# A change to a kernel

A Trainium2 kernel in Tile. Each change is traced through the code before it is run; then its result is given, and at the end why.

## The inputs

From the reference program:

~~~python
D_MODEL = 1024
BATCH = 1
SEQ = 1024
DEPTH = 2
RG_WIDTH = D_MODEL // 2
RG_BLOCKS = 8
RG_BLOCK = RG_WIDTH // RG_BLOCKS
CONV_WIDTH = 4
RG_C = 8.0
GLA_HEADS = 4
GLA_VDIM = D_MODEL // 2
GLA_KDIM = GLA_VDIM // 2
GLA_HK = GLA_KDIM // GLA_HEADS
GLA_HV = GLA_VDIM // GLA_HEADS
GLA_LOWRANK = 16
GLA_GATE_TAU = 16.0
GLA_CHUNK = 64
EVEN_IN = 2 * RG_WIDTH + 2 * GLA_KDIM + 2 * GLA_VDIM + GLA_LOWRANK
MIX_WIDTH = RG_WIDTH + GLA_VDIM
FOX_HEADS = 16
FOX_HD = D_MODEL // FOX_HEADS
FOX_BLOCK = 128
ODD_IN = 4 * D_MODEL + FOX_HEADS
D_FF = 4 * D_MODEL
N_EVEN = (DEPTH + 1) // 2
N_ODD = DEPTH // 2
ALPHA = (2 * DEPTH) ** 0.25
BETA = (8 * DEPTH) ** -0.25
LN_EPS = 1e-5
RMS_EPS = 1e-6
DEPTH_2 = 1
D_MIX = D_MODEL
D_A = D_MIX // 2
D_B = D_MIX - D_A
HEADS_A = 4
HEAD_DIM_A = D_A // HEADS_A
HEADS_B = 8
CHUNK = 128
CONV_B_WIDTH = 31
D_FF_2 = 2816
CONV_F_WIDTH = 3
D_IN = 2 * D_A + 2 * D_B
DEEPNORM_ALPHA = (2.0 * DEPTH_2) ** 0.25
_first_inputs = second_inputs
def setup_inputs(seed=0):
    out = dict(first_inputs(seed))
    for name, value in second_inputs(seed + 1).items():
        if name != "x":
            out[name + "_2"] = value
    return out
def setup_inputs(seed=0):
    import zlib
    import numpy as np
    out = dict(_drawn_inputs(seed))
    spreads = {}
    factors = {'ev_conv_b': 2.803,
     'ev_rg_ba': 44.453,
     'ev_rg_bx': 31.743,
     'ev_gla_w_up': 2.748,
     'ev_gla_b_up': 8.0,
     'ev_gla_norm_g': 6.141,
     'od_b_f': 32.28,
     'od_q_norm_g': 8.0,
     'od_k_norm_g': 8.0,
     'mlp_b1': 3.722,
     'mlp_b2': 2.675,
     'ln1_g_2': 2.69}
    for name, (base, spread) in spreads.items():
        noise = np.random.default_rng([zlib.crc32(name.encode()), seed]).standard_normal(out[name].shape)
        drawn = base * np.exp(spread * noise) if base else spread * noise
        out[name] = __import__('jax').numpy.asarray(drawn.astype(out[name].dtype))
    for name, factor in factors.items():
        out[name] = (out[name] * factor).astype(out[name].dtype)
    return out
~~~

## The kernel

This version passes the check below. Parts that the changes do not touch are left out, as marked.

~~~python
from contextlib import ExitStack
import numpy as np
import concourse.bass as bass
import concourse.tile as tile
from concourse import mybir
from concourse._compat import with_exitstack
F32 = mybir.dt.float32
F32R = mybir.dt.float32r
I32 = mybir.dt.int32
AF = mybir.ActivationFunctionType
ALU = mybir.AluOpType
AX = mybir.AxisListType
ALPHA = 4.0 ** 0.25
ALPHA2 = 2.0 ** 0.25
LN_EPS = 1e-5
RMS_EPS = 1e-6
RSQ = float(0x5F3759DF - (1 << 22) - 2 ** 31)
def _unit_index():
    idx = {}
    def add(name, n):
        for i in range(n):
            idx[name, i] = len(idx)
# ... lines 23 to 38 left out
_UNITS = _unit_index()
_COLS = [
# ... lines 41 to 46 left out
_COFF = {}
_NC = 0
# ... lines 49 to 51 left out
_ROWS = ["lng0", "lng1", "lng2", "lng3", "lnb0", "lnb1", "lnb2", "lnb3", "b2_0", "b2_1",
         "adag0", "adag1", "adag2", "adag3", "bout", "ln1g", "ln1b", "ln2g", "ln2b",
         "binv", "bsp"]
_ROFF = {n: i for i, n in enumerate(_ROWS)}
def _layout(inp):
    a = {k: np.asarray(v) for k, v in inp.items()}
    f = np.float32
    def fm(w):
        n = w.shape[1] // 128
        return w.reshape(8, 128, n, 128).transpose(2, 1, 0, 3).reshape(n, 128, 1024)
    def tm(w):
        n = w.shape[1] // 256
        return w.reshape(2, 4, 128, n, 256).transpose(3, 0, 2, 1, 4).reshape(2 * n, 128, 1024)
    def rw(w):
        return w.reshape(-1, 128, 1024)
    def cl(v):
        return v.reshape(-1, 128).T
# ... lines 69 to 107 left out
    def r5(v):
        return np.concatenate([v.reshape(-1), z512])
    rows = np.stack([lng[0], lng[1], lng[2], lng[3], lnb[0], lnb[1], lnb[2], lnb[3],
                     a["mlp_b2"][0], a["mlp_b2"][1]] + [adab[s, 2048:] for s in range(4)] +
                    [a["b_out_2"], a["ln1_g_2"], a["ln1_b_2"], a["ln2_g_2"], a["ln2_b_2"],
                     r5(a["b_in_2"][512:1024]), r5(a["b_spatial_2"])])
    small_fm = np.stack([ew[:, 2560:2576].reshape(8, 128, 16).transpose(1, 0, 2).reshape(128, 128),
                         ow[:, 4096:4112].reshape(8, 128, 16).transpose(1, 0, 2).reshape(128, 128)])
    rgw = np.stack([a["ev_rg_wa"][0], a["ev_rg_wx"][0]])
    return {
        "x": a["x"][0], "wts": wts, "ada": ada, "adag": adag, "cols": colv, "rows": rows,
        "sfm": small_fm, "rgw": rgw, "wup": a["ev_gla_w_up"][0], "wsp": a["w_spatial_2"],
    }
_CONV_STEP = 3
_EVEN_ORDER = [("v", 0), ("g", 0), ("x", 0), ("x", 1), ("y", 0), ("v", 1),
               ("y", 1), ("g", 1), ("x", 2), ("x", 3)]
_LATE = 3
_FOX_RATE = 1.12
_FIN_POOL = ((0, 0), (0, 1), (2, 0), (2, 1), (4, 0), (4, 1), (5, 0), (5, 1), (7, 0))
_FOX_ORDER = [('v', 0), ('q', 1), ('q', 2), ('g', 1), ('q', 3), ('v', 1), ('g', 2), ('g', 3), ('q', 4),
               ('g', 4), ('v', 2), ('q', 5), ('q', 6), ('g', 5), ('v', 3), ('q', 7), ('g', 6), ('g', 7)]
_ORDER = ["x", "wts", "ada", "adag", "cols", "rows", "sfm", "rgw", "wup", "wsp"]
class _Weights:
    def __init__(self, k, plan):
        self.k, self.plan = k, plan
        self.nd = self.ns = self.ng = 0
        self.look = 3
        self.stage, self.done, self.gated = {}, {}, set()
        self.written = set()
    def load(self, upto, force=False):
        k = self.k
        while self.nd < min(upto, len(self.plan), self.ns + self.look):
            u = self.plan[self.nd]
            if "src" in u and not force and u["mix"] not in self.written:
                return
            if u.get("direct"):
                self.nd += 1
                continue
            t = k.s4.tile([128, 1024], F32, tag="st", name="st")
            assert "key" in u or u["mix"] in self.written
            src = k.w_ap[_UNITS[u["key"]]] if "key" in u else u["src"]()
            k.nc.sync.dma_start(out=t, in_=src)
            self.stage[self.nd] = t
            self.nd += 1
            self.gate(self.nd - 2)
    def gate(self, i):
        u = self.plan[i] if i in self.stage else {}
        if "gate" in u and u["gate"]() is not None and i not in self.gated:
            st = self.stage[i]
            self.k.nc.gpsimd.tensor_tensor(out=st, in0=st, in1=u["gate"](), op=ALU.mult)
            self.gated.add(i)
    def split(self, upto, soft=False, lo=None):
        k, nc = self.k, self.k.nc
        while self.ns < min(upto, len(self.plan)):
# ... lines 162 to 175 left out
            else:
                d = k.w8.tile([128, 2, 1024], F32R, tag="w8", name="wu")
# ... lines 178 to 183 left out
    def get(self, key=None, n=1, ahead=1):
        i = self.ng
        if key is not None:
            assert self.plan[i].get("key") == key, (self.plan[i], key)
        self.ng += n
        self.split(i + n)
        self.split(i + n + ahead, True)
        r = [self.done.pop(j) for j in range(i, i + n)]
        return r[0] if n == 1 else r
class _K:
    pass
class _Pe:
    def __init__(self, eng):
        self.eng, self.cost = eng, 0.0
    def matmul(self, out, lhsT, rhs, **kw):
        n = int(np.prod(out.shape[1:]))
        self.cost += max(n, 256) / 2370.0 if rhs.dtype == F32R else max(n, 128) / 600.0
        return self.eng.matmul(out=out, lhsT=lhsT, rhs=rhs, **kw)
    def transpose(self, *a):
        self.cost += 0.11
        return self.eng.transpose(*a)
@with_exitstack
def tile_net(ctx: ExitStack, tc: tile.TileContext, x, wts, ada, adag, cols, rows, sfm, rgw, wup, wsp, out):
    nc = tc.nc
    k = _K()
    k.nc, k.tc, k.w_ap = nc, tc, wts
    PS = bass.MemoryType.PSUM
    cst = ctx.enter_context(tc.tile_pool(name="cst", bufs=1))
    sm = ctx.enter_context(tc.tile_pool(name="sm", bufs=4))
    b32 = ctx.enter_context(tc.tile_pool(name="b32", bufs=3))
    k.w8 = w8 = ctx.enter_context(tc.tile_pool(name="w8", bufs=9))
    k.s4 = s4 = ctx.enter_context(tc.tile_pool(name="s4", bufs=3))
    t4 = ctx.enter_context(tc.tile_pool(name="t4", bufs=5))
    psp = ctx.enter_context(tc.tile_pool(name="psp", bufs=3, space=PS))
    pbp = ctx.enter_context(tc.tile_pool(name="pbp", bufs=2, space=PS))
    drm = ctx.enter_context(tc.tile_pool(name="drm", bufs=1, space=bass.MemoryType.DRAM))
    act, dve, pool, pe = nc.scalar, nc.vector, nc.gpsimd, _Pe(nc.tensor)
    def T4(name="t"):
        return t4.tile([128, 1024], F32, tag="t4", name=name)
    def W8(name="w", shape=(128, 2, 1024), dt=F32R):
        return w8.tile(list(shape), dt, tag="w8", name=name)
    def B32(name, shape, dt):
        return b32.tile(list(shape), dt, tag="b32", name=name)
    def PSUM(name="ps"):
        return psp.tile([128, 1024], F32, tag="ps", name=name)
    def PB(name="pb"):
        return pbp.tile([128, 512], F32, tag="pb", name=name)
    def tt(o, a, b, op, eng=None):
        (eng or dve).tensor_tensor(out=o, in0=a, in1=b, op=op)
    def stt(o, a, s, b, op0, op1, eng=None):
        (eng or dve).scalar_tensor_tensor(out=o, in0=a, scalar=s, in1=b, op0=op0, op1=op1)
    def ts(o, a, s1, s2, op0, op1=None, eng=None):
        if op1 is None:
            (eng or dve).tensor_scalar(out=o, in0=a, scalar1=s1, scalar2=None, op0=op0)
        else:
            (eng or dve).tensor_scalar(out=o, in0=a, scalar1=s1, scalar2=s2, op0=op0, op1=op1)
    MUL, ADD, SUB = ALU.mult, ALU.add, ALU.subtract
    d_gate = drm.tile([4, 1024], F32, name="d_gate")
    d_z = [drm.tile([1024, 1024], F32, name=f"d_z{i}") for i in range(2)]
    d_mix = [drm.tile([8, 128, 1024], F32, name=f"d_mix{i}") for i in range(3)]
    d_f = drm.tile([16, 4, 1024], F32, name="d_f")
    col = cst.tile([128, _NC], F32, name="col")
    ident = cst.tile([128, 128], F32, name="ident")
    ones = cst.tile([128, 128], F32, name="ones")
    mod = cst.tile([128, 4, 2, 8], F32, name="mod")
    gb = cst.tile([128, 5, 2, 8], F32, name="gb")
    sc = cst.tile([128, 8], F32, name="sc")
    lsl = cst.tile([128, 4], F32, name="lsl")
    hb = cst.tile([128, 8], F32, name="hb")
    epsc = cst.tile([128, 2], F32, name="epsc")
    idmask = cst.tile([128, 2, 128], F32R, name="idmask")
    gqk = cst.tile([128, 2], F32, name="gqk")
    mrow = cst.tile([128, 2, 8, 4], F32, name="mrow")
    def C(name, i=0, n=1):
        o = _COFF[name] + i
        return col[:, o:o + n]
    def row_bc(dst, name, n=1024):
        r = _ROFF[name]
        pool.dma_start(out=dst, in_=rows[r:r + 1, 0:n].to_broadcast([128, n]))
    def smt(n, name, dt=F32):
        if n > 8:
            return sm.tile([128, 16], dt, tag="smb", bufs=6, name=name)[:, 0:n]
        return sm.tile([128, 8], dt, tag="sms", bufs=16, name=name)[:, 0:n]
# ... lines 267 to 271 left out
        for _ in range(3):
# ... lines 273 to 279 left out
    gate_row = {}
    mixw = {}
    st = _K()
    st.direct = {}
    plan = []
    def W(name, *ii):
        for i in ii:
            plan.append({"key": (name, i)})
    def part(layer, units, name, p, gate, direct=()):
        def dst(j):
            def f():
                kk = (layer, p)
                if kk not in mixw:
                    mixw[kk] = B32(f"pw{p}", (128, 4, 2, 1024), F32R)
                return mixw[kk][:, j]
            return f
        ww = []
        for j, u in enumerate(units):
            d = {"key": (name, u)}
            if (layer, p) != (2, 1) or j > 1:
                d["dst"] = dst(j)
            if gate is not None:
                d["gate"] = lambda: gate_row.get(gate)
            ww.append(d)
        mm = [{"direct": (layer, u)} if u in direct else {"src": (lambda u=u: d_mix[layer][u]), "mix": (layer, u)} for u in units]
        plan.extend(mm + ww if p == 0 and layer < 2 else ww + mm)
    def last_w(kk, j):
        def f():
            if kk not in mixw:
                mixw[kk] = B32("wl", (128, 2, 2, 1024), F32R)
            return mixw[kk][:, j]
        return f
    def mlp_plan(l):
        W(f"w1_{l}", 0, 1, 2, 3)
        for c in range(14):
            for j in (0, 1):
                plan.append({"key": (f"w2_{l}", 2 * c + j), "gate": lambda: gate_row.get(2 * l + 1)})
            W(f"w1_{l}", 2 * c + 4, 2 * c + 5) if c < 14 else None
        for j in range(28, 32):
            plan.append({"key": (f"w2_{l}", j), "gate": lambda: gate_row.get(2 * l + 1)})
            if j > 29:
                plan[-1]["dst"] = last_w(("l", l), j - 30)
# ... lines 322 to 328 left out
    W("e_fm", 10, 11)
    part(0, [0, 1, 4, 5], "e_out", 0, 0)
    part(0, [2, 6, 7, 3], "e_out", 1, 0, direct=(3,))
    mlp_plan(0)
    W("o_fm", 0, 8, 16)
    for name, n in _FOX_ORDER:
        if name == "v":
            W("o_tm", 2 * n, 2 * n + 1)
        else:
            W("o_fm", *((16 + n,) if name == "g" else (n, 8 + n)))
    part(1, [0, 1, 2, 3], "o_out", 0, 2)
    part(1, [4, 5, 6, 7], "o_out", 1, 2, direct=(7,))
    mlp_plan(1)
    W("s_fm", 8, 4, 9, 5, 10, 6, 11, 7)
    W("s_tm", 0, 1, 2, 3)
    W("s_fm", 0, 1, 2, 3)
    part(2, [0, 1, 2, 3], "s_out", 0, None, direct=(3,))
    part(2, [4, 5, 6, 7], "s_out", 1, None, direct=(4, 5, 6, 7))
    W("up", 0, 22, 1, 23)
    W("up", 2, 24, 3, 25)
# ... lines 349 to 356 left out
    st.written = ws.written
    bgq = []
    def bg(n=1):
        for _ in range(n):
            if bgq:
                try:
                    next(bgq[0])
                except StopIteration:
                    bgq.pop(0)
    def split(dst, src, eng_hi=None, eng_lo=None):
        (eng_hi or act.copy)(dst[:, 0, :], src)
        tt(dst[:, 1, :], src, dst[:, 0, :].bitcast(F32), SUB, eng_lo)
    def fm_mms(ps, w, uT, h):
        o = ps[:, h * 512:(h + 1) * 512]
        for kt in range(8):
            hi, lo = w[:, 0, kt * 128:(kt + 1) * 128], w[:, 1, kt * 128:(kt + 1) * 128]
            pe.matmul(out=o, lhsT=hi, rhs=uT[h][:, 0, kt, :], start=(kt == 0), stop=False)
            pe.matmul(out=o, lhsT=hi, rhs=uT[h][:, 1, kt, :], start=False, stop=False)
            pe.matmul(out=o, lhsT=lo, rhs=uT[h][:, 0, kt, :], start=False, stop=(kt == 7))
            yield
    def run(g):
        for _ in g:
            pass
    pend, late = [], []
    def flush(defer=False):
        while pend:
            pend.pop(0)()
        while late and not defer:
            late.pop(0)()
    def fm_unit(key, uT, evac, ahead=1, mid=None):
        w = ws.get(key, ahead=ahead)
        ps = PSUM()
        run(fm_mms(ps, w, uT, 0))
        flush()
        if mid:
            mid()
        run(fm_mms(ps, w, uT, 1))
        pend.append(lambda: evac(ps))
    def tile_mms(hs, wsx, t):
        ps = PSUM()
        n = len(hs)
        for dh in range(2):
            o = ps[:, dh * 512:(dh + 1) * 512]
            for j in range(n):
                hh, hl = hs[j][:, 0, t * 128:(t + 1) * 128], hs[j][:, 1, t * 128:(t + 1) * 128]
                wh, wl = wsx[j][:, 0, dh * 512:(dh + 1) * 512], wsx[j][:, 1, dh * 512:(dh + 1) * 512]
                pe.matmul(out=o, lhsT=hh, rhs=wh, start=(j == 0), stop=False)
                pe.matmul(out=o, lhsT=hh, rhs=wl, start=False, stop=False)
                pe.matmul(out=o, lhsT=hl, rhs=wh, start=False, stop=(j == n - 1))
        return ps
    def last_sums(hs, wsx, t):
        n = len(hs)
        def mms(o, dh, js):
            f = slice(dh * 512, (dh + 1) * 512)
            for j in js:
                hh, hl = hs[j][:, 0, t * 128:(t + 1) * 128], hs[j][:, 1, t * 128:(t + 1) * 128]
                pe.matmul(out=o, lhsT=hh, rhs=wsx[j][:, 0, f], start=(j == 0), stop=False)
                pe.matmul(out=o, lhsT=hh, rhs=wsx[j][:, 1, f], start=False, stop=False)
                pe.matmul(out=o, lhsT=hl, rhs=wsx[j][:, 0, f], start=False, stop=(j == n - 1))
# ... lines 416 to 427 left out
    def add_res(xres, ps, t):
        tt(xres[:, t, :], xres[:, t, :], ps, ADD)
    def ln_fin(s6):
        mv = smt(2, "mv")
        dve.bn_aggr(out=mv, in_=s6)
        y = rsqrt(mv[:, 1:2], 1, 1.0, LN_EPS, "ln")
        nb = smt(1, "nb")
        ts(nb, mv[:, 0:1], y, -1.0, MUL, MUL)
        return y, nb
    def narrow_split(zr, src):
        z3, s3 = zr, src.rearrange("p (k n) -> p k n", n=16)
        dve.memset(z3[:, :, 16:32].bitcast(F32), 0.0)
        act.copy(z3[:, :, 0:16], s3)
        tt(z3[:, :, 32:48], s3, z3[:, :, 0:16].bitcast(F32), SUB)
    def narrow_mms(ps, zr, uT):
        for h in range(2):
            o = ps[:, h * 512:(h + 1) * 512]
            for kt in range(8):
                if kt:
                    pe.matmul(out=o[0:16, :], lhsT=zr[:, kt, 0:16], rhs=uT[h][:, 1, kt, :], start=False, stop=False)
                pe.matmul(out=o[0:48, :], lhsT=zr[:, kt, :], rhs=uT[h][:, 0, kt, :], start=(kt == 0), stop=(kt == 7))
                if not kt:
                    pe.matmul(out=o[0:16, :], lhsT=zr[:, kt, 0:16], rhs=uT[h][:, 1, kt, :], start=False, stop=False)
                yield 0.67
    def new_uT():
        return [None, None]
    def alloc_u(uT, h):
        uT[h] = B32(f"u{h}", (128, 2, 8, 512), F32R)
    def u_tile(xz, h, kt, uT, G, B, lo=None):
        pb = PB()
        for j in range(4):
            pe.transpose(pb[:, j * 128:(j + 1) * 128], xz[:, 4 * h + j, kt * 128:(kt + 1) * 128], ident)
        uf = T4("uf")[:, 0:512]
        act.activation(out=uf, in_=pb, func=AF.Identity, scale=G[:, kt:kt + 1], bias=B[:, kt:kt + 1])
        act.copy(uT[h][:, 0, kt, :], uf)
        tt(uT[h][:, 1, kt, :], uf, uT[h][:, 0, kt, :].bitcast(F32), SUB, lo)
    def boundary(hs, wsx, xres, G, B, keys, evacs, spill=None):
        uT = new_uT()
        todo, norm = list(range(8)), []
        rr = {}
        def residual(t):
            if spill is not None:
                xr = xres[:, t, :]
                stt(xr, xr, spill[1], rr[0], MUL, MUL)
                tt(xr, xr, rr[1], ADD, None if t % 2 else pool)
                nc.sync.dma_start(out=spill[0][t * 128:(t + 1) * 128, :], in_=xr)
        for t in range(8):
            s6 = smt(12, "s6").rearrange("p (a b) -> p a b", b=6)
# ... lines 476 to 492 left out
            def z(t=t, y=y, nb=nb):
                act.activation(out=xres[:, t, :], in_=xres[:, t, :], func=AF.Identity, scale=y, bias=nb)
# ... lines 495 to 506 left out
        alloc_u(uT, 1)
        todo = list(range(8))
        for i in (1, 2):
            w.append(ws.get(keys[i], ahead=0))
# ... lines 511 to 515 left out
        for c, _ in enumerate(fm_mms(pss[0], w[0], uT, 1)):
# ... lines 517 to 525 left out
    def load_gate(s):
        g = T4("gate")
        pool.dma_start(out=g, in_=d_gate[s:s + 1, :].to_broadcast([128, 1024]))
        gate_row[s] = g
    def xrows(alpha, gname, bname, extra, gr=None, cr=None):
        if gr is None:
            rr2 = W8("xrow", (128, 2, 1024), F32)
            gr, cr = rr2[:, 0, :], rr2[:, 1, :]
        row_bc(gr, gname)
        row_bc(cr, bname)
# ... lines 536 to 544 left out
    def xprime(xres, alpha, gname, bname, extra):
        gr, cr = xrows(alpha, gname, bname, extra)
        yield
        for t in range(8):
            xr = xres[:, t, :]
            stt(xr, xr, alpha, gr, MUL, MUL)
            tt(xr, xr, cr, ADD, pool if t % 2 else None)
            yield
    sides = []
    def tick(n=1):
        for s in list(sides):
            s[1] -= n
            while s[1] <= 0:
                try:
                    s[1] += next(s[0]) or 1
                except StopIteration:
                    sides.remove(s)
                    break
    def drive(main):
        for n in main:
            tick(n or 1)
    def drain(*gens):
        while any(not gens or s[0] in gens for s in sides):
            tick()
    def side(g):
        sides.append([g, 0])
        return g
    def fm_g(key, uT, evac, ahead=1, pre=None, mid=None, fl=3):
# ... lines 573 to 575 left out
        ps = PSUM()
        for i, _ in enumerate(fm_mms(ps, w, uT, 0)):
# ... lines 578 to 582 left out
        for _ in fm_mms(ps, w, uT, 1):
            yield 1
        pend.append(lambda: evac(ps))
    def fm_last_g(keys, uT, evacs, pre=None, mid=None):
# ... lines 587 to 589 left out
        ps = [PSUM() for _ in keys]
# ... lines 591 to 600 left out
    def tm_g(key, uT, evac, ahead=1, fl=9, bias=None):
# ... lines 602 to 623 left out
    def ada_sums(acc, s, g):
        pb = PB() if s == 0 else PSUM()
        for j in range(4):
            pe.matmul(out=pb[:, j:j + 1], lhsT=acc[:, j * 128:(j + 1) * 128], rhs=ones[:, 0:1], start=True, stop=True)
        for w in range(2):
            o = _COFF["adab"] + 16 * s + 8 * w + 2 * g
            stt(mod[:, s, w, 2 * g:2 * g + 2], pb[:, 2 * w:2 * w + 2], float(w), col[:, o:o + 2], ADD, ADD)
    def ada_acc(acc, w, kt):
        if kt == 0:
            ts(acc, w, sc[:, 0:1], None, MUL)
        else:
            stt(acc, w, sc[:, kt:kt + 1], acc, MUL, ADD)
    def ada_side(jobs, step):
        def load(s, g, q):
            t = s4.tile([128, 1024], F32, tag="st", name="sta")
            nc.sync.dma_start(out=t, in_=ada[s, g, q] if g < 4 else adag[s, q])
            return t
        todo = [(s, g, q) for s, g in jobs for q in range(8 if g == 4 else 4)]
# ... lines 642 to 666 left out
                pool.dma_start(out=rr, in_=rows[_ROFF[f"adag{s}"]:_ROFF[f"adag{s}"] + 1, :])
                stt(r, ps[0:1, :], 1.0, rr, ADD, ADD)
                pool.dma_start(out=d_gate[s:s + 1, :], in_=r)
    def fold(i, s, gname, go, bname, bo):
        tt(gb[:, i, 0, :], C(gname, go, 8), mod[:, s, 1, :], MUL)
        tt(gb[:, i, 1, :], C(bname, bo, 8), mod[:, s, 1, :], MUL)
        tt(gb[:, i, 1, :], gb[:, i, 1, :], mod[:, s, 0, :], ADD)
    def start(keys, evacs, mid):
        nc.sync.dma_start(out=col, in_=cols)
        xin = B32("xin", (128, 8, 1024), F32)
        x3 = x.rearrange("(t p) f -> p t f", p=128)
        def load(g):
            f = slice(g * 256, (g + 1) * 256)
            r = []
            for i in range(2):
                t = W8("ada", (128, 2, 1024), F32)
                nc.sync.dma_start(out=t, in_=ada[0, g, 2 * i:2 * i + 2].rearrange("q p n -> p q n"))
                r.append(t)
            nc.sync.dma_start(out=xin[:, :, f], in_=x3[:, :, f])
            return r
        stage = [load(0)]
        ws.load(1)
        pool.memset(ident, 0.0)
        pool.affine_select(out=ident, in_=ident, compare_op=ALU.not_equal, fill=1.0, base=0, pattern=[[-1, 128]],
                           channel_multiplier=1)
        dve.memset(ones, 1.0)
        dve.memset(epsc[:, 0:1], RMS_EPS)
        dve.memset(epsc[:, 1:2], LN_EPS)
        act.activation(out=sc, in_=C("c", 0, 8), func=AF.Sigmoid)
        tt(sc, sc, C("c", 0, 8), MUL)
        uT = new_uT()
        alloc_u(uT, 0)
        alloc_u(uT, 1)
        pss = [PSUM() for _ in range(3)]
        gens = []
        def sums(g):
            acc = T4("acc")[:, 0:512]
            for kt in range(8):
                ada_acc(acc, stage[g][kt // 4][:, kt // 2 % 2, (kt % 2) * 512:(kt % 2) * 512 + 512], kt)
            return acc
        stage.append(load(1))
        acc = sums(0)
        for g in range(4):
            ada_sums(acc, 0, g)
            if g < 3:
                w = ws.get(keys[g], ahead=0)
                gens += [[fm_mms(pss[g], w, uT, h), 0] for h in range(2)]
                ws.load(g + 2)
                if g < 2:
                    stage.append(load(g + 2))
                acc = sums(g + 1)
            for kt in (2 * g, 2 * g + 1):
                for h in range(2):
                    u_tile(xin, h, kt, uT, mod[:, 0, 1, :], mod[:, 0, 0, :], None if g == 3 and h else pool)
            for kt in (2 * g, 2 * g + 1):
                for q in gens:
                    while q[1] <= kt:
                        next(q[0])
                        q[1] += 1
        mid()
        for i in range(3):
            evacs[i](pss[i])
        return uT
# ... lines 730 to 746 left out
    def even():
        P = [_K(), _K()]
# ... lines 749 to 751 left out
        def ev_q(p):
            def f(ps):
                P[p].qk = W8("qk", (128, 2, 1024), F32)
                act.activation(out=P[p].qk[:, 0, :], in_=ps, func=AF.Copy, scale=0.125)
            return f
        def ev_k(p):
            def f(ps):
                act.copy(P[p].qk[:, 1, :], ps)
                ok.add(("k", p))
            return f
        zf = T4("zf")[:, 0:128]
        pool.dma_start(out=zf, in_=sfm[0])
        zr = t4.tile([128, 8, 48], F32R, tag="t4", name="zr")
        uT = start([("e_fm", 0), ("e_fm", 2), ("e_fm", 1)], [ev_q(0), ev_k(0), ev_q(1)],
                   lambda: narrow_split(zr, zf))
        wk = B32("wk", (128, 8, 1024), F32)
        wu = wk[0:16, 6, 128:384]
        nc.sync.dma_start(out=wu, in_=wup)
        m01 = wk[:, 7, :]
        pool.memset(m01, 1.0)
        pool.memset(m01.rearrange("p (n c) -> p n c", c=64)[:, :, 0:1], 0.0)
        bd = wk[:, 4, :].rearrange("p (r g c) -> p r g c", r=4, g=2)
        pool.memset(wk[:, 4, :], 0.0)
        for g in range(2):
            for b in range(2):
                pool.dma_start(out=bd[64 * b:64 * b + 64, :, g, 64 * b:64 * b + 64],
                               in_=rgw[g].rearrange("(r b) i j -> b i r j", b=2)[b])
        zl = wk[0:16, 5, :]
        dmix = d_mix[0]
        def zlow():
            ws.split(ws.ng + 1, True)
            ps = PSUM()
            yield from narrow_mms(ps, zr, uT)
            act.copy(zl, ps[0:16, :])
            tt(zl, zl, ps[32:48, :], ADD)
            ok.add("zl")
        def ev_v(p):
            def f(ps, t0):
                if t0 == 0:
                    P[p].v = W8("v", (128, 8, 256), F32)
                act.copy(P[p].v[:, t0:t0 + 4, :], ps.rearrange("p (a b) -> p a b", b=256))
                if t0:
                    ok.add(("v", p))
            return f
        def ev_g(p):
            def f(ps, t0):
                if t0 == 0:
                    P[p].g = W8("g", (128, 8, 256), F32)
                o = P[p].g[:, t0:t0 + 4, :]
                act.activation(out=o, in_=ps.rearrange("p (a b) -> p a b", b=256), func=AF.Silu)
                if t0:
                    ok.add(("g", p))
            return f
        def gla(p):
            X = P[p]
            a, b, ke = wk[:, 1, :], wk[:, 2, :], wk[:, 3, :]
            while ("k", p) not in ok or "zl" not in ok:
                yield 0.05
# ... lines 810 to 823 left out
            b3 = b.rearrange("p (n c) -> p n c", c=64)
            q, kk = X.qk[:, 0, :], X.qk[:, 1, :]
            tt(ke.rearrange("p (n c) -> p n c", c=64), b3[:, :, 63:64].to_broadcast([128, 16, 64]), b3, SUB)
            act.activation(out=X.dec, in_=b3[:, :, 63], func=AF.Exp, scale=1.0 / 16)
# ... lines 828 to 832 left out
            yield 1.05
            tt(ke, kk, ke, MUL)
            yield 5.55
            tt(kk, kk, b, MUL)
            yield 6
            ket = b.rearrange("p (t c) -> p t c", c=128)
# ... lines 839 to 844 left out
            while ("v", p) not in ok:
                yield 1.55
            X.S = W8("S", (128, 16, 128), F32)
            dve.memset(X.S[:, 0, :], 0.0)
            for c in range(2):
# ... lines 850 to 911 left out
        R = [_K() for _ in range(4)]
        def ev_x(r):
            def f(ps):
                X = R[r]
                X.xc = xc = T4("xc") if r % 2 else wk[:, 0, :]
                act.activation(out=xc, in_=ps, func=AF.Identity, scale=C("convw", 4 * r + 3), bias=C("convb", r))
                for s in (1, 2, 3):
                    stt(xc[:, s:1024], ps[:, 0:1024 - s], C("convw", 4 * r + 3 - s), xc[:, s:1024], MUL, ADD)
                ok.add(("x", r))
            return f
        def rg():
# ... lines 923 to 925 left out
            for r in range(4):
                X = R[r]
                while ("x", r) not in ok:
                    yield 1.55
                yield 8
                G2 = W8("rgg", (128, 2, 1024), F32)
                for g in range(2):
                    ps = PSUM()
# ... lines 934 to 957 left out
        def ev_y(r):
            def f(ps):
                while r < 3 and ("h", r) not in ok:
                    tick()
                gy = T4("gy")
                act.activation(out=gy, in_=ps, func=AF.Gelu_apprx_tanh)
                if r == 3:
                    drain(rgs)
                tt(gy, R[r].h, gy, MUL)
                if r < 3:
                    pool.dma_start(out=dmix[r], in_=gy)
                    st.written.add((0, r))
                else:
                    st.direct[0, r] = W8("mixd")
                    split(st.direct[0, r], gy)
            return f
# ... lines 974 to 987 left out
        def glas():
            yield from gla(0)
            yield from gla(1)
# ... lines 991 to 996 left out
    def mixer_tail(loader, alpha=1.0, free=None, last=8, lead=0):
        for i in range(8):
            ws.split(ws.ng + i + 1)
            yield 2.0
        i = ws.ng
        ws.ng += 8
        w = [blocks(j) for j in range(i, i + 8)]
        if "key" in ws.plan[i]:
            w = w[4:] + w[:4]
        xres = st.xres = B32("xres", (128, 8, 1024), F32)
        for t in range(8):
            nc.sync.dma_start(out=xres[:, t, :], in_=loader(t))
        def ev(ps, t):
            xr = xres[:, t, :]
            if alpha == 1.0:
                tt(xr, xr, ps, ADD)
            else:
                stt(xr, xr, alpha, ps, MUL, ADD)
        prev = []
        i = st.part2 = ws.ng
        def mms(ps, t, dh, js):
            o = ps[:, dh * 512:(dh + 1) * 512]
            for j in js:
                hh, hl = w[j][:, 0, t * 128:(t + 1) * 128], w[j][:, 1, t * 128:(t + 1) * 128]
                wh, wl = w[4 + j][:, 0, dh * 512:(dh + 1) * 512], w[4 + j][:, 1, dh * 512:(dh + 1) * 512]
                pe.matmul(out=o, lhsT=hh, rhs=wh, start=(j == 0), stop=False)
                pe.matmul(out=o, lhsT=hh, rhs=wl, start=False, stop=False)
                pe.matmul(out=o, lhsT=hl, rhs=wh, start=False, stop=(j == 3))
                yield 1
# ... lines 1026 to 1047 left out
    def tail_end():
        i = st.part2
        ws.split(i + 8)
        ws.ng += 8
        return [blocks(j) for j in range(i, i + 8)]
    def blocks(j):
        d = ws.plan[j].get("direct")
        return st.direct[d] if d else ws.done.pop(j)
    def mlp_evac(l, f, hs):
        def g(ps):
            h = W8("h")
            r = T4("r")
            act.activation(out=r, in_=ps, func=AF.Relu, bias=C("b1", 32 * l + f), scale=1.0)
            act.activation(out=r, in_=r, func=AF.Square)
            act.copy(h[:, 0, :], r)
            tt(h[:, 1, :], r, h[:, 0, :].bitcast(F32), SUB)
            hs[f] = h
        return g
# ... lines 1066 to 1098 left out
        live = True
        def step(g):
            c0 = pe.cost
            r = next(g, 0)
            c = (pe.cost - c0) / 0.648
            tick(max(c, 0.25))
            return r, c
        def other():
            r, c = step(b)
            return r != 0, max(c, r if isinstance(r, float) else 0.1)
# ... lines 1109 to 1129 left out
    def fox(bargs, tail):
# ... lines 1131 to 1138 left out
        st0 = T4("fst")
        nc.sync.dma_start(out=st0[:, 0:128], in_=sfm[1])
        zr = t4.tile([128, 8, 48], F32R, tag="t4", name="zr")
        narrow_split(zr, st0[:, 0:128])
        blk = sm.tile([128, 128], F32, tag="blk", bufs=1, name="blk")
# ... lines 1144 to 1146 left out
        pool.memset(mrow, 1.0)
        gq, gk = gqk[:, 0:1], gqk[:, 1:2]
        ts(gq, C("qg"), -0.125 / 128, None, MUL)
        ts(gk, C("kg"), -1.0 / 128, None, MUL)
        vt, qk, sig, out_sb = {}, {}, {}, {}
        normq = []
        w = {}
        def wk(i):
            if not w:
                w[0] = B32("wk", (128, 8, 1024), F32)
            return w[0][:, i, :]
        def ev_qk(n, i):
            def f(ps):
                dst = wk(3 + 2 * (n % 2) + i)
                qk[n, i] = dst
                act.copy(dst, ps)
                sq = T4("sq")
                act.activation(out=sq, in_=ps, func=AF.Square)
                normq.append((dst, sq, (gq, gk)[i], ("qk", n, i)))
            return f
        def ev_sig(n):
            def f(ps):
                sig[n] = wk(n % 2) if n < 7 else T4("sig")
                act.activation(out=sig[n], in_=ps, func=AF.Tanh, scale=0.5)
                ok.add(("sig", n))
            return f
        def ev_v(m):
            def f(ps, t0):
                if t0 == 0:
                    vt[m] = W8("v", (128, 8, 4, 65), F32)
                    pool.memset(vt[m][:, :, :, 64:65], 2.0)
                act.copy(vt[m][:, t0:t0 + 4, :, 0:64], ps.rearrange("p (t h d) -> p t h d", t=4, h=4))
                if t0:
                    ok.add(("v", m))
            return f
        def norms():
            for _ in range(16):
# ... lines 1184 to 1188 left out
                for h in range(2):
                    s = slice(h * 512, (h + 1) * 512)
                    pe.matmul(out=ps[:, s], lhsT=blk, rhs=sq[:, s], start=True, stop=True)
                y0, v = wk(7), sq
                act.activation(out=y0, in_=ps, func=AF.Ln, bias=epsc[:, 0:1], scale=1.0 / 64)
                ts(v, ps, 64 * RMS_EPS, None, ADD)
# ... lines 1195 to 1205 left out
        def forget():
            ws.split(ws.ng + 2)
            ps = PSUM()
            for i, n in enumerate(narrow_mms(ps, zr, uT)):
                if i == 1:
                    flush()
                yield n
            fr = W8("fr", (128, 2, 1024), F32)
            a, b = fr[0:16, 0, :], fr[0:16, 1, :]
            act.activation(out=a, in_=ps[0:16, :], func=AF.Identity, bias=C("bf")[0:16], scale=1.0)
# ... lines 1216 to 1251 left out
        class Head:
            def __init__(self, n):
                self.n, self.j, self.h = n, n // 2, n % 2
            def tiles(self):
# ... lines 1256 to 1279 left out
            def rowmax(self):
                X = self
# ... lines 1282 to 1293 left out
            def put(self):
                X = self
                mr = mrow[:, X.h]
                ts(mr[:, :, 2].bitcast(F32R), X.mx, -1.0, None, MUL)
                stt(mr[:, :, 3].bitcast(F32R), X.mx, -1.0, mr[:, :, 2], MUL, SUB)
                yield
                ps = PSUM()
                for t in range(8):
                    pe.transpose(ps[0:4, t * 128:(t + 1) * 128], mr[:, t, :], ident)
                act.copy(X.A[64:68, 0, :], ps[0:4, :])
                yield
            def scores(self, nxt):
                X = self
# ... lines 1307 to 1310 left out
                def pv(i, p):
                    for t in range(i, 8):
                        pe.matmul(out=pb[t // 4][:, (t % 4) * 128:(t % 4) * 128 + 65],
                                  lhsT=p[:, t * 128:(t + 1) * 128], rhs=v[:, i, hv, :],
                                  start=(i == 0 and t % 4 == 0), stop=(i == t), skip_group_check=True)
# ... lines 1316 to 1335 left out
                def close():
                    if X.j not in out_sb:
                        out_sb[X.j] = (wk(2) if X.j < 7 else T4("o")).rearrange("p (t c) -> p t c", c=128)
                    o = out_sb[X.j]
                    for b in range(2):
                        p3 = pb[b].rearrange("p (t c) -> p t c", c=128)
                        rl = smt(4, "rl")
                        dve.reciprocal(out=rl, in_=p3[:, :, 64])
                        tt(o[:, 4 * b:4 * b + 4, 64 * X.h:64 * X.h + 64], p3[:, :, 0:64],
                           rl.unsqueeze(2).to_broadcast([128, 4, 64]), MUL)
                self.close = close
        def finish_pair(j):
            ps = PSUM()
            for t in range(8):
                pe.transpose(ps[:, t * 128:(t + 1) * 128], out_sb[j][:, t, :], ident)
            stt(sig[j], sig[j], 1.0, ps, ADD, MUL)
            if j < 7:
                pool.dma_start(out=d_mix[1][j], in_=sig[j])
                st.written.add((1, j))
            else:
                st.direct[1, j] = W8("mixd")
                split(st.direct[1, j], sig[j])
        def heads():
            X = Head(0)
# ... lines 1360 to 1367 left out
            for n in range(16):
                N = Head(n + 1) if n < 15 else None
                while ("v", X.j // 2) not in ok:
                    yield (("v", X.j // 2),)
                def nxt(i):
# ... lines 1373 to 1388 left out
                    elif i == 1:
                        for _ in N.t:
                            yield
                        if N.n == 15:
                            ok.add("wk")
                        N.m = N.rowmax()
                    else:
# ... lines 1396 to 1412 left out
                X = N
# ... lines 1414 to 1417 left out
        uT = boundary(*bargs, [ev_qk(0, 0), ev_qk(0, 1), ev_sig(0)], spill=(d_z[0], ALPHA, "lng1", "lnb1", None))
        side(norms())
        zip_cost(heads(), proj(), lambda: _FOX_RATE, lambda: ws.split(st.part2 + 7))
        drain()
    def second(bargs, spill):
        ok = st.ok = set()
        w = {}
        sg, ua, V, vq = {}, {}, [None, None], []
        def wk(i):
            if not w:
                w[0] = B32("wk", (128, 8, 1024), F32)
            return w[0][:, i, :]
        def ev_g(r):
            def f(ps):
                s_ = sg[r] = T4("sg")
                act.activation(out=s_, in_=ps, func=AF.Sigmoid, bias=C("bing", r), scale=1.0)
            return f
        def ev_a(r):
            def f(ps):
                stt(wk(r).rearrange("p (two m) -> p m two", two=2), ps.rearrange("p (m two) -> p m two", two=2),
                    C("bina", r), sg.pop(r).rearrange("p (m two) -> p m two", two=2), ADD, MUL)
                ok.add(("x", r))
            return f
        def conv():
            for r in range(4):
                while ("x", r) not in ok:
                    yield 5.0
                tp = T4("cv")
                xe, xo, xs = wk(r)[:, 0:512], wk(r)[:, 512:1024], tp[:, 0:512]
                ya, yc, yb = wk(4 + r)[:, 0:512], wk(4 + r)[:, 512:1024], tp[:, 512:1024]
                tt(xs, xe, xo, ADD)
                act.activation(out=ya, in_=xe, func=AF.Identity, scale=h31(r, 0, 0), bias=C("c31b", r))
# ... lines 1450 to 1463 left out
        def ev_v(g):
            def f(ps, t0):
                if t0 == 0:
                    V[g] = W8("v", (128, 8, 256), F32)
                o = V[g][:, t0:t0 + 4, :]
                act.activation(out=o, in_=ps.rearrange("p (a b) -> p a b", b=256), func=AF.Gelu)
                vq.append((g, t0, o))
            return f
# ... lines 1472 to 1492 left out
        def ev_u(r):
            def f(ps):
                u_ = ua[r] = T4("ua")
                act.activation(out=u_, in_=ps, func=AF.Gelu, bias=C("binu", r), scale=1.0)
                ok.add(("u", r))
            return f
# ... lines 1499 to 1601 left out
        def h31(r, par, j):
            return C("c31", 31 * r + 30 - 2 * j - par)
        smx = sm.tile([128, 128], F32, tag="blk", bufs=1, name="smx")
# ... lines 1605 to 1612 left out
        uT = boundary(*bargs, [ev_g(0), ev_a(0), ev_g(1)], spill=spill)
        ws2 = W8("ws2", (128, 2, 4, 128), F32)
        wsm = [ws2[:, 0], ws2[:, 1]]
        br = w8.tile([1, 3, 512], F32R, tag="w8", name="br")
# ... lines 1617 to 1628 left out
    def ffn(bargs, xres):
        hs = {}
        ga = {}
        def conv3(ps, f):
            a = T4("c3")
            act.activation(out=a, in_=ps, func=AF.Identity, scale=C("cfw", 3 * f + 2), bias=C("cfb", f))
            stt(a[:, 1:1024], ps[:, 0:1023], C("cfw", 3 * f + 1), a[:, 1:1024], MUL, ADD)
            stt(a[:, 2:1024], ps[:, 0:1022], C("cfw", 3 * f), a[:, 2:1024], MUL, ADD)
            return a
        def ev_g(f):
            def g(ps):
                a = ga[f] = conv3(ps, f)
                act.activation(out=a, in_=a, func=AF.Silu)
            return g
        def gated(f, a):
            tt(a, a, ga.pop(f), MUL)
            hs[f] = W8("h")
            split(hs[f], a)
        def ev_v(f):
            def g(ps):
                a = conv3(ps, 22 + f)
                late.append(lambda: gated(f, a))
            return g
        uT = boundary(*bargs, [ev_g(0), ev_v(0), ev_g(1)])
# ... lines 1653 to 1664 left out
            for f in (2 * c + 4, 2 * c + 5):
                if f < 22:
                    fm_unit(("up", f), uT, ev_g(f))
                    fm_unit(("up", 22 + f), uT, ev_v(f), ahead=(1 if f % 2 == 0 else 2),
                            mid=(lambda: ws.split(ws.ng + 4)) if f == 21 else None)
        flush()
        w2 = ws.get(("dn", 18), n=4, ahead=0)
        return [hs[i] for i in range(18, 22)], w2
    def finish(hs, wsx, xres):
        rr2 = B32("orow", (128, 2, 1024), F32)
        row_bc(rr2[:, 0, :], "ln2g")
        row_bc(rr2[:, 1, :], "ln2b")
        later = []
        def scale(t, mean, y):
            for dh in range(2):
                f = slice(dh * 512, (dh + 1) * 512)
                xr = xres[:, t, f]
                if (t, dh) in _FIN_POOL:
                    nb = smt(1, "nb")
                    ts(nb, mean, y, -1.0, MUL, MUL)
                    act.activation(out=xr, in_=xr, func=AF.Identity, scale=y, bias=nb)
                    tt(xr, xr, rr2[:, 0, f], MUL, pool)
                    tt(xr, xr, rr2[:, 1, f], ADD, pool)
                else:
                    stt(xr, xr, mean, rr2[:, 0, f], SUB, MUL)
                    stt(xr, xr, y, rr2[:, 1, f], MUL, ADD)
                nc.sync.dma_start(out=out[t * 128:(t + 1) * 128, f], in_=xr)
        group = []
        for t in range(8):
            group.append(t)
            if len(group) == 1:
                mv = smt(4, "mvp").rearrange("p (a b) -> p a b", b=2)
            s6 = smt(12, "s6").rearrange("p (a b) -> p a b", b=6)
            for dh, o in enumerate(last_sums(hs, wsx, t)):
                f = slice(dh * 512, (dh + 1) * 512)
                tt(xres[:, t, f], xres[:, t, f], o, ADD)
                dve.bn_stats(out=s6[:, dh, :], in_=xres[:, t, f])
            dve.bn_aggr(out=mv[:, len(group) - 1, :], in_=s6)
            if later and t < 7:
                scale(*later.pop(0))
            if len(group) == 2 or t > 5:
                y = rsqrt(mv[:, 0:len(group), 1], len(group), 1.0, LN_EPS, "ln")
                for i, tg in enumerate(group):
                    later.append((tg, mv[:, i, 0:1], y[:, i:i + 1]))
                group = []
            if t == 6:
                scale(*later.pop(0))
        for g in later:
            scale(*g)
    with tc.manual_schedule():
# ... lines 1715 to 1717 left out
        xres, w2 = st.xres, tail_end()
        def mlp_sub(l):
            hs = {}
            i = 2 * l
            uT = boundary(w2[4:8], w2[0:4], xres, gb[:, i, 0, :], gb[:, i, 1, :], [(f"w1_{l}", i) for i in range(3)],
                          [mlp_evac(l, f, hs) for f in range(3)])
            load_gate(i + 1)
            bgq.append(xprime(xres, ALPHA, f"lng{i}", f"lnb{i}", (f"b2_{l}", i + 1)))
            return mlp(l, uT, xres, hs)
# ... lines 1727 to 1731 left out
        def fox_tail():
            load_gate(2)
            yield from mixer_tail(lambda t: d_z[0][t * 128:(t + 1) * 128, :], free=lambda: "wk" in st.ok, last=4)
        fox((hs, w2, xres, gb[:, 1, 0, :], gb[:, 1, 1, :], [("o_fm", 0), ("o_fm", 8), ("o_fm", 16)]),
            fox_tail())
        xres, w2 = st.xres, tail_end()
# ... lines 1738 to 1740 left out
        xres, w2 = st.xres, tail_end()
# ... lines 1742 to 1744 left out
def kernel(**inputs):
# ... lines 1746 to 1750 left out
    for name in _ORDER:
        a = np.ascontiguousarray(lay[name])
        arrays[f"in_{name}_dram"] = a
        args.append(nc.dram_tensor(f"in_{name}_dram", a.shape, mybir.dt.from_np(a.dtype), kind="ExternalInput").ap())
    args.append(nc.dram_tensor("out_0_dram", (1024, 1024), F32, kind="ExternalOutput").ap())
# ... lines 1756 to 1760 left out
~~~

## The check

Each version is built for the chip and then run in the instruction-level simulator with its race detector on. The run must end, and the outputs must be finite and agree with the reference within bounds. A version can fail by a data race, a semaphore race, a deadlock, NaN or inf, wrong values, a read of memory that it has not written, or a refusal by the build. The simulator fills memory that was never written with NaN and refuses most reads of bytes that still belong to an earlier tile. Tile gives a tile its slot at its first write; tiles of one tag take their slots in the order in which the code first writes them, while other ready work may be reordered; a deadlock over slots is found when the kernel is built.

## Change 1, to the kernel above

~~~diff
--- before.py
+++ after.py
@@ -118,6 +118,7 @@
         "x": a["x"][0], "wts": wts, "ada": ada, "adag": adag, "cols": colv, "rows": rows,
         "sfm": small_fm, "rgw": rgw, "wup": a["ev_gla_w_up"][0], "wsp": a["w_spatial_2"],
     }
+_W8, _S4, _T4 = 21, 3, 4
 _CONV_STEP = 3
 _EVEN_ORDER = [("v", 0), ("g", 0), ("x", 0), ("x", 1), ("y", 0), ("v", 1),
                ("y", 1), ("g", 1), ("x", 2), ("x", 3)]
@@ -210,10 +211,9 @@
     PS = bass.MemoryType.PSUM
     cst = ctx.enter_context(tc.tile_pool(name="cst", bufs=1))
     sm = ctx.enter_context(tc.tile_pool(name="sm", bufs=4))
-    b32 = ctx.enter_context(tc.tile_pool(name="b32", bufs=3))
-    k.w8 = w8 = ctx.enter_context(tc.tile_pool(name="w8", bufs=9))
-    k.s4 = s4 = ctx.enter_context(tc.tile_pool(name="s4", bufs=3))
-    t4 = ctx.enter_context(tc.tile_pool(name="t4", bufs=5))
+    k.w8 = w8 = ctx.enter_context(tc.tile_pool(name="w8", bufs=_W8))
+    k.s4 = s4 = ctx.enter_context(tc.tile_pool(name="s4", bufs=_S4))
+    t4 = ctx.enter_context(tc.tile_pool(name="t4", bufs=_T4))
     psp = ctx.enter_context(tc.tile_pool(name="psp", bufs=3, space=PS))
     pbp = ctx.enter_context(tc.tile_pool(name="pbp", bufs=2, space=PS))
     drm = ctx.enter_context(tc.tile_pool(name="drm", bufs=1, space=bass.MemoryType.DRAM))
@@ -222,8 +222,18 @@
         return t4.tile([128, 1024], F32, tag="t4", name=name)
     def W8(name="w", shape=(128, 2, 1024), dt=F32R):
         return w8.tile(list(shape), dt, tag="w8", name=name)
-    def B32(name, shape, dt):
-        return b32.tile(list(shape), dt, tag="b32", name=name)
+    class Rows:
+        def __init__(self, name):
+            self.t = [W8(name, (128, 2, 1024), F32) for _ in range(4)]
+        def __getitem__(self, at):
+            p, i, f = at
+            return self.t[i // 2][p, i % 2, f]
+    class Ops:
+        def __init__(self, name):
+            self.t = [W8(name, (128, 2, 2, 512)) for _ in range(4)]
+        def __getitem__(self, at):
+            p, part, kt, f = at
+            return self.t[kt // 2][p, part, kt % 2, f]
     def PSUM(name="ps"):
         return psp.tile([128, 1024], F32, tag="ps", name=name)
     def PB(name="pb"):
@@ -288,10 +298,7 @@
     def part(layer, units, name, p, gate, direct=()):
         def dst(j):
             def f():
-                kk = (layer, p)
-                if kk not in mixw:
-                    mixw[kk] = B32(f"pw{p}", (128, 4, 2, 1024), F32R)
-                return mixw[kk][:, j]
+                return W8(f"pw{p}")
             return f
         ww = []
         for j, u in enumerate(units):
@@ -305,9 +312,7 @@
         plan.extend(mm + ww if p == 0 and layer < 2 else ww + mm)
     def last_w(kk, j):
         def f():
-            if kk not in mixw:
-                mixw[kk] = B32("wl", (128, 2, 2, 1024), F32R)
-            return mixw[kk][:, j]
+            return W8("wl")
         return f
     def mlp_plan(l):
         W(f"w1_{l}", 0, 1, 2, 3)
@@ -452,7 +457,7 @@
     def new_uT():
         return [None, None]
     def alloc_u(uT, h):
-        uT[h] = B32(f"u{h}", (128, 2, 8, 512), F32R)
+        uT[h] = Ops(f"u{h}")
     def u_tile(xz, h, kt, uT, G, B, lo=None):
         pb = PB()
         for j in range(4):
@@ -673,7 +678,7 @@
         tt(gb[:, i, 1, :], gb[:, i, 1, :], mod[:, s, 0, :], ADD)
     def start(keys, evacs, mid):
         nc.sync.dma_start(out=col, in_=cols)
-        xin = B32("xin", (128, 8, 1024), F32)
+        xin = Rows("xin")
         x3 = x.rearrange("(t p) f -> p t f", p=128)
         def load(g):
             f = slice(g * 256, (g + 1) * 256)
@@ -682,7 +687,8 @@
                 t = W8("ada", (128, 2, 1024), F32)
                 nc.sync.dma_start(out=t, in_=ada[0, g, 2 * i:2 * i + 2].rearrange("q p n -> p q n"))
                 r.append(t)
-            nc.sync.dma_start(out=xin[:, :, f], in_=x3[:, :, f])
+            for i in range(4):
+                nc.sync.dma_start(out=xin.t[i][:, :, f], in_=x3[:, 2 * i:2 * i + 2, f])
             return r
         stage = [load(0)]
         ws.load(1)
@@ -764,7 +770,7 @@
         zr = t4.tile([128, 8, 48], F32R, tag="t4", name="zr")
         uT = start([("e_fm", 0), ("e_fm", 2), ("e_fm", 1)], [ev_q(0), ev_k(0), ev_q(1)],
                    lambda: narrow_split(zr, zf))
-        wk = B32("wk", (128, 8, 1024), F32)
+        wk = Rows("wk")
         wu = wk[0:16, 6, 128:384]
         nc.sync.dma_start(out=wu, in_=wup)
         m01 = wk[:, 7, :]
@@ -1003,7 +1009,7 @@
         w = [blocks(j) for j in range(i, i + 8)]
         if "key" in ws.plan[i]:
             w = w[4:] + w[:4]
-        xres = st.xres = B32("xres", (128, 8, 1024), F32)
+        xres = st.xres = Rows("xres")
         for t in range(8):
             nc.sync.dma_start(out=xres[:, t, :], in_=loader(t))
         def ev(ps, t):
@@ -1153,7 +1159,7 @@
         w = {}
         def wk(i):
             if not w:
-                w[0] = B32("wk", (128, 8, 1024), F32)
+                w[0] = Rows("wk")
             return w[0][:, i, :]
         def ev_qk(n, i):
             def f(ps):
@@ -1425,7 +1431,7 @@
         sg, ua, V, vq = {}, {}, [None, None], []
         def wk(i):
             if not w:
-                w[0] = B32("wk", (128, 8, 1024), F32)
+                w[0] = Rows("wk")
             return w[0][:, i, :]
         def ev_g(r):
             def f(ps):
@@ -1671,7 +1677,7 @@
         w2 = ws.get(("dn", 18), n=4, ahead=0)
         return [hs[i] for i in range(18, 22)], w2
     def finish(hs, wsx, xres):
-        rr2 = B32("orow", (128, 2, 1024), F32)
+        rr2 = W8("orow", (128, 2, 1024), F32)
         row_bc(rr2[:, 0, :], "ln2g")
         row_bc(rr2[:, 1, :], "ln2b")
         later = []
~~~

### Trace

1. The hunks in order.
   - New constants `_W8, _S4, _T4 = 21, 3, 4`.
   - Pool `b32` (3 slots) goes. `w8` grows from 9 to 21 slots, `s4` stays at 3, `t4` drops from 5 to 4.
   - `B32` becomes `Rows` (four W8 tiles, each two rows of 1024) and `Ops` (four W8 tiles, each hi/lo for two `kt`).
   - `part.dst` and `last_w` return one fresh W8 per weight unit instead of a slice of a shared tile.
   - `alloc_u` uses `Ops`.
   - `xin`, the three `wk` and `xres` use `Rows`.
   - The `xin` load becomes four DMAs per column group.
   - `orow` becomes one W8. PSUM pools, DRAM tiles and tags `st`, `ps` and `pb` are untouched.

2. Space. Most W8 tiles hold 2*1024*4 = 8192 B, but `vt[m] = W8("v", (128, 8, 4, 65), F32)` needs 8*4*65*4 = 8320 B, and that sets the slot size.
   - Before: 3*32768 + 9*8320 + 3*4096 + 5*4096 = 98304 + 74880 + 12288 + 20480 = 205952 B.
   - After: 21*8320 + 12288 + 4*4096 = 174720 + 12288 + 16384 = 203392 B.
   - `cst` and `sm` do not change, so the total falls by 2560 B. The Trainium skill's SBUF page leaves about 208 KiB usable, and the earlier version fitted. The size of `col` depends on left-out lines, but it is common to both sums. Space does not refuse the build.

3. `Rows` indexing. `self.t[i // 2][p, i % 2, f]` requires an integer `i`. Printed uses include `wk[0:16, 6, 128:384]`, `wk[:, 7, :]`, `wk[:, 4, :]`, `wk[0:16, 5, :]`, `xres[:, t, :]`, `xres[:, t, f]` and `xz[:, 4 * h + j, ...]`. Every one has an integer middle index. Row 7 maps to tile 3, half 1; row 0 to tile 0, half 0. `xin.t[i][:, :, f]` addresses tiles directly. Uses in left-out lines cannot be checked.

4. `Ops` indexing. `uT[h][:, 0, kt, :]` gives `t[kt // 2][:, 0, kt % 2, :]`, which is 512 contiguous F32R elements. kt=0 is tile 0 slot 0, kt=3 is tile 1 slot 1, kt=7 is tile 3 slot 1. `fm_mms`, `narrow_mms` and `u_tile` all use this form. Matmul operands still start at partition 0 and run contiguously, with N = 512 within one bank.

5. The `xin` DMA. For i=0..3, the destination is [128, 2, 256] and the source `x3[:, 2 * i:2 * i + 2, f]` is [128, 2, 256]. Row t lands in tile t//2, half t%2, which is where `u_tile` reads 4h+j. For g=0 columns 0:256 arrive, and `kt in (0, 1)` reads columns 0:256; for g=3 columns 768:1024 feed kt 6 and 7. `load(g + 2)` at g=1 issues the last group. Every read is preceded by its write.

6. Weight destinations. Before, `mixw[kk][:, j]` was [128, 2, 1024]; now `W8` has that same shape and dtype. Consumers index `w[:, 0, ...]` and `wsx[j][:, 1, ...]`. `f()` must be called once per unit, or two tiles would appear; its call lies in the left-out part of `split`. The plan entry's closure suggests one call per unit, but that line is not visible.

7. Can the joint tag run out of slots? Slots come at first write, in code order.
   - In the passing code, at any point at most 9 W8 tiles and at most 3 B32 tiles hold slots: 9 + 3*4 = 21 pieces.
   - Each new piece starts no earlier than its old block (first write of a part against first write of the whole) and ends no later (last use of the part). `orow` needs 1 piece where it had 4.
   - So at every first write, in the same code order, the holders number at most 21 including the new one. A piece such as row 2 of `wk`, written late, was already counted inside the old block.
   - Does sharing let a waiting piece block other W8 tiles? It can delay them, but each release it waits for stands earlier in code, so no cycle forms. This closes with the count of 21.

8. `t4` at 4, in `start`. `zf` is live until `mid()`. `acc` is live from `sums(g + 1)` to the next `ada_sums`. `uf` is transient. `zr` is first written in `narrow_split` under `mid()`, when the last `acc` is dead. That is `zf` + `acc` + `uf` = 3, so one slot is spare.

9. `t4` in the MLP parts and `ffn`. `mlp_evac` holds `r` for one evacuation beside `gate`: 2, plus any `acc` from `ada_side` (left out). In `ffn`, `ev_g(0)`, `ev_v(0)`, `ev_g(1)` give `ga[0]`, `a`, `ga[1]`: 3. For a middle pair such as f=10, `ga[10]` and `a` exist, and `flush()` runs `late` right after `pend`, so 2 or 3 are live. In `second`, `sg` is popped by `ev_a`, and `cv` and `ua` follow. How long each `ua` lives is partly left out.

10. `t4` in `fox`. At the start `st0` ends with `narrow_split`. `zr` stays until `forget`, and `ev_qk(0, 0)` and `ev_qk(0, 1)` queue two `sq`: 3. Near the end, `sig[7] = T4("sig")`, `out_sb[7] = T4("o")` and the gate row from `load_gate(2)` can coexist: 3. Is `p` in `scores` also T4, with two in flight? Its allocation is in left-out lines. If so, five tiles could want slots at once and head 15 could have to wait for one. If `p` is single, or the gate ends earlier, four suffice. The printed lines show three and do not prove a fifth.

11. `t4` in `even`. `zr` ends at `zlow`. `xc` takes T4 for r = 1 and 3 only, `gy` is brief, and a gate row comes later. Printed lines give at most four: two `xc`, `gy` and the gate. The fourth slot covers it, and `acc` of `ada_side` is out of sight.

12. Races and stale bytes. Tile draws dependencies from the tiles' accesses, and no semaphore or raw address is added. `m01` and `bd` are memset before their partial writes. Row 6 of `wk` is written on 16 partitions by `wup` and read there as `wu`. Splitting the blocks only shortens lifetimes, and Python references to a piece still count its accesses.

13. Weighing. The enlarged `w8` is closed by the count of 21, space by 2560 B freed, and indices by integer rows. The riskiest element is `bufs=_T4` at 4 during the last fox heads. The visible holders there (`sig[7]`, `out_sb[7]`, gate) leave one slot. The new access most exposed is a late `Rows` piece of `wk` or `xres`, closed by `self.t[i // 2][p, i % 2, f]` and the count in step 7. The forecast is a pass, with a slot deadlock at build over tag `t4` as the main alternative.

Verdict before the run: it passes the check (chance of passing: 58 in 100).

### Result

The version passed the check.

## Why change 1 passed

A near version deadlocked:

~~~text
DeadlockException: Deadlock detected!
Tile st_9957 (needed by I-9958, InstDMACopy from kernel.py::150) is waiting for a slot of tag 'st' (without tag= or offset=, a tile's tag is its name) of pool 's4' (bufs=3); all of that tag's slots are held by st_9411, st_9556, st_9561.
Tile v_9776 (needed by I-9777, InstMemset from kernel.py::1183) is waiting for a slot of tag 'w8' of pool 'w8' (bufs=20); all of that tag's slots are held by A_9338, A_9665, B_9339, B_9666, u0_7822, u0_7823, u0_7824, u0_7825, u1_8077, u1_8078, u1_8079, u1_8080, v_8484, wk_8278, wk_8279, wk_8280, wk_8281, wu_9408, wu_9553, wu_9558.
[cut]
~~~

From that version to this one:

~~~diff
--- before.py
+++ after.py
@@ -119,5 +119,5 @@
         "sfm": small_fm, "rgw": rgw, "wup": a["ev_gla_w_up"][0], "wsp": a["w_spatial_2"],
     }
-_W8, _S4, _T4 = 20, 3, 6
+_W8, _S4, _T4 = 21, 3, 4
 _CONV_STEP = 3
 _EVEN_ORDER = [("v", 0), ("g", 0), ("x", 0), ("x", 1), ("y", 0), ("v", 1),
~~~

The code's own sum decides it. The old kernel had `w8` `bufs=9` and `b32` `bufs=3`, and each 32 KiB block slot is now at most four `w8` pieces (`wl` is two, `orow` one), so the same holders need at most 9 + 3*4 = 21 slots. `_W8 = 21` supplies them.

The near version had `_W8` at 20, and its message shows that load. The holders are two `A`, two `B`, one `v` and three `wu` (8 single tiles), plus four `u0`, four `u1` and four `wk` (three old blocks, 12 pieces). Those 20 fill the tag, and `v_9776` is the 21st. Its `InstMemset` is likely `pool.memset(vt[m][:, :, :, 64:65], 2.0)`. The old pools held the same set as 9 singles and 3 blocks.

The three `st` slots held while `st_9957` waits are likely staged weights stuck behind the missing `w8` slot; the cut message does not show the whole cycle.

The differing line also moved `_T4` from 6 to 4, yet the message's printed part names no `t4` tile, and 4 proved enough. Space closes too: 21*8320 + 3*4096 + 4*4096 = 203392 B against 205952 B before. The near version's deadlock was found while building, so it gave no program for a chip.

The trace in hindsight. The forecast was right. Step 7 decided it: "9 + 3*4 = 21 pieces", which the near message matches tile for tile, 20 held and one waiting. Step 13 called `bufs=_T4` the riskiest element, while the near run broke on `w8` one slot short, a place step 7 had already closed. Steps 9 to 11 rested partly on left-out lines; the pass settles the doubt in step 10 about a fifth `t4` holder, and those in steps 9 and 11 about `ada_side`. Step 6 assumed one `f()` call per weight unit without seeing the call. Whether 3 slots of `t4` would do is not run.

To carry over. When separate tile pools are merged under one tag and large blocks are cut into pieces, add the old slots in the new unit (here 9 + 3*4) and compare the sum with the new `bufs`; where the old pools could be full at the same moment, one slot fewer can deadlock the build.
